# A change to a kernel

A Trainium2 kernel in raw Bass. Each change is traced through the code before it is run; then its result is given, and at the end why.

## The inputs

From the reference program:

~~~python
D_MODEL = 1024
BATCH = 1
SEQ = 512
DEPTH = 2
N_MIXERS = 2
Q_BLOCK = 128
NORM_EPS = 1e-6
FOX_HEADS = 16
FOX_HEAD_DIM = D_MODEL // FOX_HEADS
FOX_WIDTH = FOX_HEADS * FOX_HEAD_DIM
MLA_HEADS = 16
MLA_NOPE_DIM = 64
MLA_ROPE_DIM = 32
MLA_V_DIM = 64
MLA_Q_RANK = 384
MLA_KV_RANK = 256
ROPE_BASE = 10000.0
D_FF = 2816
CONV_WIDTH = 3
N_FOX_LAYERS = (DEPTH + 1) // 2
N_MLA_LAYERS = DEPTH // 2
kernel_name = 'hybrid_fox_mla_convffn_adaln'
_drawn_inputs = setup_inputs
def setup_inputs(seed: int = 0) -> dict:
    key = jax.random.key(seed)
    ks = jax.random.split(key, 20)
    D = D_MODEL
    nrm = jax.random.normal
    f32 = jnp.float32
    x = nrm(ks[0], (BATCH, SEQ, D), f32)
    c = nrm(ks[1], (BATCH, D), f32)
    ada_w = nrm(ks[2], (DEPTH, 2, D, 3 * D), f32) * D ** -0.5
    ada_b = 0.02 * nrm(ks[3], (DEPTH, 2, 3 * D), f32)
    fox_w_in = nrm(ks[4], (N_FOX_LAYERS, D, 3 * FOX_WIDTH + FOX_HEADS), f32) * D ** -0.5
    fox_w_in = fox_w_in.at[..., 3 * FOX_WIDTH:].multiply(0.1)
    fox_b_f = jnp.linspace(2.0, 6.0, FOX_HEADS, dtype=f32)[None, :] + 0.1 * nrm(ks[5], (N_FOX_LAYERS, FOX_HEADS), f32)
    fox_w_o = nrm(ks[6], (N_FOX_LAYERS, FOX_WIDTH, D), f32) * FOX_WIDTH ** -0.5
    mla_w_a = nrm(ks[7], (N_MLA_LAYERS, D, MLA_Q_RANK + MLA_KV_RANK + MLA_ROPE_DIM), f32) * D ** -0.5
    mla_g_q = 1.0 + 0.02 * nrm(ks[8], (N_MLA_LAYERS, MLA_Q_RANK), f32)
    mla_g_kv = 1.0 + 0.02 * nrm(ks[9], (N_MLA_LAYERS, MLA_KV_RANK), f32)
    mla_w_uq = nrm(ks[10], (N_MLA_LAYERS, MLA_Q_RANK, MLA_HEADS * (MLA_NOPE_DIM + MLA_ROPE_DIM)), f32) * MLA_Q_RANK ** -0.5
    mla_w_ukv = nrm(ks[11], (N_MLA_LAYERS, MLA_KV_RANK, MLA_HEADS * (MLA_NOPE_DIM + MLA_V_DIM)), f32) * MLA_KV_RANK ** -0.5
    mla_w_o = nrm(ks[12], (N_MLA_LAYERS, MLA_HEADS * MLA_V_DIM, D), f32) * (MLA_HEADS * MLA_V_DIM) ** -0.5
    ffn_w_in = nrm(ks[13], (DEPTH, D, 2 * D_FF), f32) * D ** -0.5
    ffn_conv_w = nrm(ks[14], (DEPTH, CONV_WIDTH, 2 * D_FF), f32) * CONV_WIDTH ** -0.5
    ffn_conv_b = 0.02 * nrm(ks[15], (DEPTH, 2 * D_FF), f32)
    ffn_w_out = nrm(ks[16], (DEPTH, D_FF, D), f32) * D_FF ** -0.5
    final_g = 1.0 + 0.02 * nrm(ks[17], (D,), f32)
    return {'x': x, 'c': c, 'ada_w': ada_w, 'ada_b': ada_b,
            'fox_w_in': fox_w_in, 'fox_b_f': fox_b_f, 'fox_w_o': fox_w_o,
            'mla_w_a': mla_w_a, 'mla_g_q': mla_g_q, 'mla_g_kv': mla_g_kv,
            'mla_w_uq': mla_w_uq, 'mla_w_ukv': mla_w_ukv, 'mla_w_o': mla_w_o,
            'ffn_w_in': ffn_w_in, 'ffn_conv_w': ffn_conv_w, 'ffn_conv_b': ffn_conv_b,
            'ffn_w_out': ffn_w_out, 'final_g': final_g}
def setup_inputs(seed=0):
    import zlib
    import numpy as np
    out = dict(_drawn_inputs(seed))
    spreads = {}
    factors = {'mla_g_q': 8.0, 'mla_g_kv': 8.0, 'ffn_conv_b': 3.645, 'final_g': 2.886}
    for name, (base, spread) in spreads.items():
        noise = np.random.default_rng([zlib.crc32(name.encode()), seed]).standard_normal(out[name].shape)
        drawn = base * np.exp(spread * noise) if base else spread * noise
        out[name] = jnp.asarray(drawn.astype(out[name].dtype))
    for name, factor in factors.items():
        out[name] = (out[name] * factor).astype(out[name].dtype)
    return out
~~~

## The kernel

This version passes the check below. Parts that the changes do not touch are left out, as marked.

~~~python
from contextlib import ExitStack
import numpy as np
import concourse.bass as bass
from concourse import mybir
F32 = mybir.dt.float32
F32R = mybir.dt.float32r
BF16 = mybir.dt.bfloat16
ALU = mybir.AluOpType
ACT = mybir.ActivationFunctionType
AX = mybir.AxisListType
P = 128
D = 1024
DT = D // P
S = 512
QB = S // P
HEADS = 16
HD = 64
# ... lines 18 to 23 left out
FFT = FF // P
DOWN_K = (8, 7, 7)
SUBS = 4
MODT = 3 * DT
EPS = 1e-6
FOX_SCALE = float(HD) ** -0.5
# ... lines 30 to 68 left out
GK = AW // D
FIRST = ((D, 2 * P), (D + 2 * P, 2 * P), (D + 4 * P, 4 * P), (0, 4 * P), (4 * P, 4 * P))
BLOCKS = len(FIRST)
# ... lines 72 to 116 left out
def build(nc, x, c, ada_w, ada_b, fox_w_in, fox_b_f, fox_w_o, mla_w_a, mla_g_q, mla_g_kv,
          mla_w_uq, mla_w_ukv, mla_w_o, ffn_w_in, ffn_conv_w, ffn_conv_b, ffn_w_out, final_g,
          rope, out):
    with ExitStack() as ctx:
        def sb(name, shape, dt):
            return ctx.enter_context(nc.sbuf_tensor(name, shape, dt))
        def sem(name):
            return ctx.enter_context(nc.semaphore(name))
# ... lines 125 to 154 left out
        mod = sb("mod", [P, SUBS, MODT], F32)
# ... lines 156 to 161 left out
        pick_all = sb("pick_all", [P, 1], F32)
        f_bias = sb("f_bias", [HEADS, 1], F32)
        x_ssq = sb("x_ssq", [P, QB], F32)
        shift_c = sb("shift_c", [P, 2], F32)
# ... lines 166 to 173 left out
        SC = [bank(f"sc{i}") for i in range(2)]
        TR = [bank(f"tr{i}") for i in range(2)]
# ... lines 176 to 187 left out
        def raw_tile(n):
            if isinstance(n, int) and n < 2:
                return (mid, soft)[n][:, 12 * S:14 * S].rearrange("p (t q) -> p t q", q=P)
            return raw[:, n % 2, :, :]
# ... lines 192 to 219 left out
        def tr_half(bk):
            return TR[bk][:, 0:QB * HD].rearrange("p (k d) -> p k d", d=HD)
# ... lines 222 to 231 left out
        def pbank(w, par):
            return (T_FOX + 3 * par + w) % 2
        def ccol(l, tap, f):
            return conv[:, l, tap, f:f + 1] if isinstance(f, int) else conv[:, l, tap, bass.ds(f, 1)]
        prob = [tmp[:, 0, :], tmp[:, 1, :], tmp[:, 5, :], diag[:, :]]
        vT = tmp[:, 2, :]
        fga = [tmp[0:HEADS, i, :] for i in (0, 1, 2, 3, 2)]
        F_PSUM = OV[0]
        hpre = [tmp[:, 2 + i, :] for i in range(2)]
        sqb = [tmp[:, i, :] for i in range(2)]
        squares = ada_w_sb[:, 1, D:2 * D]
        rb_sb = diag[:, :]
        def first(i):
            return isinstance(i, int) and i == 0
        def turned_unit(i, s):
            return None if first(i) and s < 2 else s - 2
        def took_p(r):
            return r - (r + 6) // FOX_TR
        def took_v(r):
            return (r + 6) // FOX_TR
        def mla_p(x):
            return x + 1 - (x + 4) // MLA_TR
        def mla_v(x):
            return (x + 4) // MLA_TR
        raw_in = [sem(f"raw_in{i}") for i in range(2)]
        first_in = [sem(f"first_in{i}") for i in range(2)]
        w_hi = sem("w_hi")
        w_lo = sem("w_lo")
        mm = sem("mm")
        ev_a = sem("ev_a")
        ev_d = sem("ev_d")
        u_hi = sem("u_hi")
        u_lo = sem("u_lo")
        z_t = sem("z_t")
        z_s = sem("z_s")
        z_c = sem("z_c")
        c_acc = sem("c_acc")
        c_p = sem("c_p")
        c_s = sem("c_s")
        vec_in = sem("vec_in")
        conv_in = sem("conv_in")
        rest_in = sem("rest_in")
        rope_in = sem("rope_in")
        consts = sem("consts")
        pc = sem("pc")
        cols_t = sem("cols_t")
        cols_r = sem("cols_r")
        x_in = [sem(f"x_in{i}") for i in range(QB)]
        x_t = sem("x_t")
        x_e = sem("x_e")
        ada_in = [sem(f"ada_in{i}") for i in range(2)]
        ada_used = sem("ada_used")
        ada_acc = sem("ada_acc")
        ada0_in = [[sem(f"ada0_in{i}_{h}") for h in range(2)] for i in range(BLOCKS)]
        f_in = sem("f_in")
        f_hi = sem("f_hi")
        f_lo = sem("f_lo")
        f_mm = sem("f_mm")
        pick_ok = sem("pick_ok")
        block_row = sem("block_row")
        block_sb = sem("block_sb")
        block_cols = sem("block_cols")
        first_hi = sem("first_hi")
        first_lo = sem("first_lo")
# ... lines 296 to 301 stand in the diff
        row_sb = sem("row_sb")
        rows_d = sem("rows_d")
        gate_sb = sem("gate_sb")
        gate_cols = sem("gate_cols")
        gate_ok = sem("gate_ok")
        ada_cols = sem("ada_cols")
        mod_pre = sem("mod_pre")
        mod_ok = sem("mod_ok")
        sil = sem("sil")
        sq = sem("sq")
        ssq_s = sem("ssq_s")
        mean = sem("mean")
        dev = sem("dev")
        rstd = sem("rstd")
        rb = sem("rb")
        pre = sem("pre")
        h_hi = sem("h_hi")
        h_lo = sem("h_lo")
        cn_pre = sem("cn_pre")
        cn_hi = sem("cn_hi")
        cn_lo = sem("cn_lo")
        fg_d = sem("fg_d")
        fg_a = sem("fg_a")
        cum_ok = sem("cum_ok")
        score = sem("score")
        nmax_s = sem("nmax_s")
        expd = sem("expd")
        rinv_s = sem("rinv_s")
        pn = sem("pn")
        tr_r = sem("tr_r")
        p_out = sem("p_out")
        v_out = sem("v_out")
        pv = sem("pv")
        o_hi = sem("o_hi")
        o_lo = sem("o_lo")
        kr = sem("kr")
        kr_own = sem("kr_own")
        kr_twin = sem("kr_twin")
        tap = sem("tap")
        silu_s = sem("silu_s")
        gate_s = sem("gate_s")
        g_hi = sem("g_hi")
        g_lo = sem("g_lo")
        z_a = sem("z_a")
        z_tap = sem("z_tap")
        z_d = sem("z_d")
        fin = sem("fin")
        fin_t = sem("fin_t")
        fin_e = sem("fin_e")
        fin_d = sem("fin_d")
        out_s = sem("out_s")
        xs = [tmp[:, 2 * i:2 * i + 2, :].rearrange("p a s -> p (a s)") for i in range(2)] + \
             [ada_w_sb[:, 0, i * D:(i + 1) * D] for i in range(2)]
        stage = tmp[:, 4:6, :].rearrange("p a (j q) -> p (a j) q", q=P)
        def first_w(b):
            n = FIRST[b][1]
            if b < FIRST_SCALES:
                at = DT * (FIRST[b][0] - D)
                return first_scale[:, at:at + DT * n].rearrange("p (t n) -> p t n", n=n)
            return (mid, soft)[b - FIRST_SCALES][:, 0:DT * n].rearrange("p (t n) -> p t n", n=n)
        row_w = rows[:, 0:S]
        row_g = rows[:, S:S + GW]
        def block_psum(b):
            return SC[b % 2][:, 0:FIRST[b][1]]
        def block_turned(b):
            return TR[b % 2][:, 0:FIRST[b][1] // P]
        taps_in = soft[:, S:S + 8 * P].rearrange("p (j q) -> p j q", q=P)
        def fin_bank(f, t):
            if f == 0:
                return (SC + TR)[t]
# ... lines 372 to 384 left out
        def _(sp):
# ... lines 386 to 398 left out
            def ada_load(p):
# ... lines 400 to 409 left out
                else:
                    k0 = g * GK * P
                    to = ada_tiles(p)
                    src = w[k0:k0 + GK * P, 2 * D:3 * D].rearrange("(t p) n -> p t n", p=P)
                sp.dma_start(to, src).then_inc(ada_in[p % 2], 16)
            def rows_out(n):
# ... lines 416 to 421 left out
                else:
# ... lines 423 to 425 left out
                    to, row, done = mod_in[:, 0:2 * DT], row_w, ada_cols
# ... lines 427 to 435 left out
            def first_weight(j):
                sp.dma_start(raw_tile(j), fox[:, j * D:j * D + P].rearrange("(t p) n -> p t n", p=P)
                             ).then_inc(first_in[j], 16)
            for b in range(BLOCKS):
                c0, n = FIRST[b]
                for h in range(2):
                    k0 = h * (DT // 2)
                    sp.dma_start(first_w(b)[:, k0:k0 + DT // 2, :],
                                 ada_w[0, 0][k0 * P:(k0 + DT // 2) * P, c0:c0 + n].rearrange("(t p) n -> p t n", p=P)
# ... lines 445 to 457 left out
            sp.wait_ge(block_row, BLOCKS)
# ... lines 459 to 485 left out
            def mlp(l):
# ... lines 487 to 499 left out
                def down(i, j):
                    k0 = sum(DOWN_K[:j % 3]) * P
# ... lines 502 to 504 left out
                    load(C_DOWN[l] + j, kt, ffn_w_out[l][k0:k0 + kt * P, m:m + P] if isinstance(i, int) else
                         ffn_w_out[l][k0:k0 + kt * P, bass.ds(m, P)])
# ... lines 507 to 556 left out
        def _(pool):
# ... lines 558 to 578 left out
            def shift_sum(n0, side, k):
# ... lines 580 to 584 left out
                pool.tensor_tensor(prod[:, :, :], raw[:, n0 % 2, 0:DT, :],
                                   mod[:, k, 0:DT].rearrange("p (t o) -> p t o", o=1).broadcast_to([P, DT, P]),
# ... lines 587 to 604 left out
        def _(act):
            def split(n0, i=0, per=0):
# ... lines 607 to 614 left out
                act.activation(wh[:, n0 % 2, 0:kt, :], (raw_tile(n0) if not per else raw[:, n0 % 2, :, :])[:, 0:kt, :], ACT.Copy).then_inc(w_hi, 1)
# ... lines 616 to 622 left out
            def high(k, kt):
                act.wait_ge(pre, DT * k + kt + 1)
                act.activation(h_tile(k, kt, True), hpre[kt % 2] if k else first_pre(kt), ACT.Identity, bias=mod[:, k, kt:kt + 1]).then_inc(h_hi, 1)
            def z_take(j, n, C, T):
                act.wait_ge(c_acc, C_SUM[n] + 2 * SUM_OPS)
                act.wait_ge(mm, C + j + 1)
                act.activation(z_tile(j), PJ[(T + j) % 2][:, :], ACT.Copy).then_inc(z_t, 1)
            def modulated_late(k, n, C, T):
# ... lines 631 to 640 left out
                act.activation(shift_c[:, :], SC[1][:, 0:2], ACT.Copy).then_inc(c_s, 1)
            def z_shift(j, n):
                act.wait_ge(c_s, U_MOD[n] + 2)
                act.activation(z_tile(j), z_tile(j), ACT.Identity, bias=shift_c[:, j:j + 1]).then_inc(z_c, 1)
                act.wait_ge(z_c, 2 * (U_MOD[n] - 1) + j + 1)
            def block_take(b):
                act.wait_ge(block_row, b + 1)
                if b:
                    act.wait_ge(block_cols, b)
                act.activation(row_w[:, 0:FIRST[b][1]], block_psum(b), ACT.Copy).then_inc(block_sb, 1)
            def first_high(kt):
                act.activation(first_u(kt, True), xT[:, kt, :], ACT.Identity, scale=mod[:, 0, DT + kt:DT + kt + 1]
                               ).then_inc(first_hi, 1)
            def first_z(j):
                act.wait_ge(mm, j + 1)
                act.activation(z_tile(j), PJ[(T_FOX + j) % 2][:, :], ACT.Copy, scale=(FOX_SCALE, 1.0)[j]
                               ).then_inc(z_t, 1)
            act.wait_ge(cols_t, 1)
            act.activation(cols[:, :], TR[0][:, 0:V_ROWS], ACT.Copy).then_inc(cols_r, 1)
            act.wait_ge(cols_r, 1)
            act.activation(csil[:, :], cols[:, V_C:V_C + DT], ACT.Silu).then_inc(sil, 1)
            act.wait_ge(consts, 6)
            sqrt_table(0)
            for t in range(QB):
                act.wait_ge(x_in[t], 16)
                if t:
                    act.wait_ge(sq, t)
                act.activation(squares, xs[t], ACT.Square, accum_out=x_ssq[:, t:t + 1]).then_inc(sq, 1)
                act.wait_ge(x_t, 2 * t + 1)
                act.activation(xT[:, 0:4, t * P:(t + 1) * P], SC[0][:, :], ACT.Copy).then_inc(x_e, 1)
            act.wait_ge(sq, QB)
            act.activation(stat[:, 0, :], x_ssq[:, :], ACT.Sqrt, bias=eps[:, 0:1], scale=1.0 / D).then_inc(dev, 1)
            act.wait_ge(x_e, QB)
            act.wait_ge(x_ev, QB)
            block_take(0)
            split(C_FOX)
            act.wait_ge(block_ok, 1)
            first_high(0)
            first_high(1)
            act.wait_ge(rb, 1)
            act.activation(rb_sb, OV[1][:, :], ACT.Copy).then_inc(rb_copy, 1)
            block_take(1)
            act.wait_ge(block_ok, 2)
            first_high(2)
            first_high(3)
            act.activation(early[:, 7:8], eps[:, 0:1], ACT.Exp)
            act.wait_ge(f_in, 16)
            act.activation(f_wh[:, :, :], f_raw[:, :, :], ACT.Copy).then_inc(f_hi, 1)
            block_take(2)
            split(C_FOX + 1)
            act.wait_ge(block_ok, 3)
            for kt in range(4, DT):
                first_high(kt)
            block_take(3)
            first_z(0)
            act.wait_ge(block_ok, 4)
            for kt in range(4):
                high(0, kt)
            block_take(4)
            split(C_FOX + 2)
            act.wait_ge(block_ok, 5)
            for kt in range(4, DT):
                if kt == DT - 2:
                    act.wait_ge(f_bias_s, 1)
# ... lines 705 to 711 stand in the diff
                               ).then_inc(ev_a, 1)
            def fox_k(n, par):
                act.wait_ge(mm, n + 1)
                act.activation(k_tile(gh, par), PJ[pbank(1, par)][:, :], ACT.Copy).then_inc(ev_a, 1)
            def fox_v(n, par):
                act.wait_ge(mm, n + 1)
                act.activation(vT[:, 0:S // 2], PJ[pbank(2, par)][:, 0:S // 2], ACT.Copy).then_inc(ev_a, 1)
            act.wait_ge(fg_a, 1)
# ... lines 720 to 728 stand in the diff
                act.activation(to, z_tile(j), ACT.Identity, bias=shift_c[:, j:j + 1]).then_inc(ev_a, 1)
            act.activation(early[:, 7:8], eps[:, 0:1], ACT.Exp)
            split(C_FOX + 3)
            act.wait_ge(fg_d, 5)
            act.activation(cum[HD:HD + 3 * HEADS, :], cum[0:3 * HEADS, :].bitcast(F32), ACT.Copy).then_inc(cum_ok, 1)
            act.wait_ge(cols_t, 2)
            act.activation(conv[:, :, :, :], TR[1][:, 0:16 * FFT], ACT.Copy).then_inc(cols_r, 1)
            def mod_rows(k):
                act.wait_ge(ada_used, summed(G_ROWS[k]))
                if k > 1:
                    act.wait_ge(ada_cols, 16 * (k - 1))
                act.activation(row_w, (OV[1] if k == 1 else SC[0])[:, :], ACT.Copy).then_inc(row_sb, 1)
            def gate_rows(k):
                act.wait_ge(ada_used, summed(G_GATE[k]))
                if k:
                    act.wait_ge(gate_cols, 16 * k)
                act.activation(row_g, (SC[1] if k else OV[1])[:, 0:GW], ACT.Copy).then_inc(gate_sb, 1)
            def rows_take(n):
                is_gate, k = ADA_GROUPS[n]
                if is_gate:
                    gate_rows(k)
                else:
                    mod_rows(k)
            def exp(u, unit, b):
                nc_ = (b + 1) * P
                act.wait_ge(nmax_s, unit + 1)
                act.activation(prob[u % 4][:, 0:nc_], SC[u % 2][:, 0:nc_], ACT.Exp,
                               bias=nmax[:, u % 8:u % 8 + 1], accum_out=rsum[:, u % 8:u % 8 + 1]
                               ).then_inc(expd, 1)
            def turned(h, b, r, bk):
                act.wait_ge(tr_r, r + 1)
                act.activation(pt32(h, b), TR[bk][:, 0:(b + 1) * P].rearrange("p (k q) -> p k q", q=P), ACT.Copy
                               ).then_inc(p_out, 1)
            def pair_take(t, done=0):
                act.wait_ge(pv, t * 2 + (2 * done + 2))
                act.activation(tile(gh, t), OV[0][:, :], ACT.Copy).then_inc(o_hi, 1)
            def fox_step(i, w, fill, nxt):
                j, d = divmod(w, 4)
                R = i * (2 * FOX_TR) + R_FOX
                n0 = C_FOX + 3 * (j + 1)
                if w < 8:
                    for s in halves(w):
                        exp(s, i * 16 + (U_FOX + s), d)
                if w or not first(i):
                    for v in halves(w - 1):
                        turned(v % 2, v % 8 // 2, R + fox_turn(v), fox_turn(v) % 2)
                if (d == 1 and (j or not first(i))) or w == 8:
                    pair_take(i * 2 + (j - 1))
                if w < 8 and d == 0:
                    split_after(n0 - 1, i, 6, nxt)
                    fox_v(i * 6 + (n0 - 1), j)
                if fill and d == 1:
                    split_after(n0, i, 6, nxt)
                    fox_q(i * 6 + n0, 1 - j)
                if fill and d == 2:
                    split_after(n0 + 1, i, 6, nxt)
                    fox_k(i * 6 + (n0 + 1), 1 - j)
            def split_after(n0, i, per, nxt):
                act.wait_ge(mm, i * per + (n0 + 1))
                if nxt is None:
                    split(n0 + 2, i, per)
                else:
                    split(nxt + n0 + 2)
# ... lines 792 to 801 left out
            def latents_hi(n, done):
                for j in range(n):
                    act.wait_ge(cn_pre, done + j + 1)
                    act.activation(ckv_tile(gh, j) if n == KVRT else hh[:, j, :],
                                   z_tile(j) if n == KVRT else tmp[:, j, :], ACT.Copy).then_inc(cn_hi, 1)
            def residual(m, tile0, norm_n, j):
# ... lines 808 to 811 left out
                if norm_n in U0:
# ... lines 813 to 815 left out
                    s1 = mod[:, k, DT + m:DT + m + 1] if isinstance(m, int) else mod[:, k, bass.ds(m + DT, 1)]
                    act.activation(u_tile(norm_n, m, True), src, ACT.Identity, scale=s1).then_inc(u_hi, 1)
# ... lines 818 to 836 left out
            def mlp(l, norm_n):
                C, T = C_UP[l], T_UP[l]
                def pair(i, par, nxt):
                    m = i * 2 + par
                    for side, y in ((0, tmp[:, par, :]), (1, tmp[:, 2 + par, :])):
# ... lines 842 to 844 left out
                        act.activation(y, PJ[(T + j) % 2][:, :], ACT.Identity, bias=ccol(l, 3, f),
                                       scale=ccol(l, 2, f)).then_inc(ev_a, 1)
# ... lines 847 to 851 left out
                act.activation(tmp[:, 1, :], PJ[T % 2][:, :], ACT.Identity, bias=ccol(l, 3, 1),
                               scale=ccol(l, 2, 1)).then_inc(ev_a, 3)
                for side in range(2):
                    act.wait_ge(z_s, 2 * l + side + 3)
                    z_shift(side, 5 if l else 1)
                    act.activation(tmp[:, 2 * side, :], z_tile(side), ACT.Identity, bias=ccol(l, 3, side * FFT),
                                   scale=ccol(l, 2, side * FFT)).then_inc(z_a, 1)
                split_after(C + 3, 0, 4, None)
                act.activation(tmp[:, 3, :], PJ[(T + 1) % 2][:, :], ACT.Identity, bias=ccol(l, 3, 1 + FFT),
                               scale=ccol(l, 2, 1 + FFT)).then_inc(ev_a, 1)
# ... lines 862 to 932 left out
            def mla_nope(n_q, par, taken=1):
                act.wait_ge(mm, n_q + 1)
                act.activation(q32(par)[0:HD, :], PJ[T_MLA % 2][0:HD, :], ACT.Copy, scale=MLA_SCALE
                               ).then_inc(ev_a, taken)
            def mla_take_v(n_kv):
                act.wait_ge(mm, n_kv + 1)
                act.activation(vT[0:HD, :], PJ[(T_MLA + 1) % 2][HD:P, :], ACT.Copy).then_inc(ev_a, 1)
# ... lines 940 to 944 left out
            act.activation(k32(0)[MQ:P, :], k32(0)[HD:MQ, :], ACT.Copy).then_inc(kr_own, 1)
# ... lines 946 to 982 left out
            for f in range(2):
                for t in (1, 3):
                    act.wait_ge(fin_t, fin_done(f, t))
                    act.activation(xs[t][:, f * S:(f + 1) * S], fin_bank(f, t)[:, :], ACT.Identity,
                                   scale=stat[:, 1, t:t + 1]).then_inc(fin_e, 1)
        @block.vector
        def _(dve):
            def f32(ap):
                return ap.bitcast(F32)
            def split(n0, i=0, per=0):
                kt = chunk_k(n0)
                dve.wait_ge(w_hi, i * per + (n0 + 1))
                dve.tensor_tensor(wl[:, n0 % 2, 0:kt, :], (raw_tile(n0) if not per else raw[:, n0 % 2, :, :])[:, 0:kt, :],
# ... lines 996 to 1001 left out
            def shift_scale(k):
                dve.wait_ge(ada_cols, 16 * k)
                dve.tensor_tensor(mod[:, k, 0:2 * DT], mod_in[:, 0:2 * DT],
# ... lines 1005 to 1007 left out
                dve.tensor_scalar(mod[:, k, DT:2 * DT], mod[:, k, DT:2 * DT], 1.0, None, ALU.add
                                  ).then_inc(mod_ok, 1)
            def gate(k):
                dve.wait_ge(gate_cols, 16 * (k + 1))
                dve.tensor_tensor(mod[:, k, 2 * DT:MODT], mod_in[:, 2 * DT:MODT],
# ... lines 1013 to 1057 left out
            def block_mod(b):
                first, n = FIRST[b][0] // P, FIRST[b][1] // P
                dve.wait_ge(block_cols, b + 1)
                dve.scalar_tensor_tensor(out=mod[:, 0, first:first + n], in0=block_turned(b),
                                         scalar=1.0 if b < FIRST_SCALES else 0.0, in1=cols[:, V_B + first:V_B + first + n],
                                         op0=ALU.add, op1=ALU.add).then_inc(block_ok, 1)
            def modulated(k, norm_n, late=None):
# ... lines 1065 to 1069 left out
                def low(kt):
                    dve.wait_ge(h_hi, DT * k + kt + 1)
                    dve.scalar_tensor_tensor(out=h_tile(k, kt, False), in0=hpre[kt % 2], scalar=mod[:, k, kt:kt + 1],
# ... lines 1073 to 1078 left out
                for kt in range(DT):
                    if kt >= 2:
                        dve.wait_ge(h_lo, DT * k + kt - 1)
                    dve.scalar_tensor_tensor(out=hpre[kt % 2], in0=xT[:, kt, :],
                                             scalar=mod[:, k, DT + kt:DT + kt + 1], in1=OV[1][:, :],
# ... lines 1084 to 1091 left out
                    split(late + 3)
                    scaled(0)
                    scaled(1)
            def first_lows(kts):
                for kt in kts:
                    dve.wait_ge(first_hi, kt + 1)
                    dve.scalar_tensor_tensor(out=first_u(kt, False), in0=xT[:, kt, :], scalar=mod[:, 0, DT + kt:DT + kt + 1],
                                             in1=f32(first_u(kt, True)), op0=ALU.mult, op1=ALU.subtract
                                             ).then_inc(first_lo, 1)
            def first_pres(kts):
                for kt in kts:
                    dve.scalar_tensor_tensor(out=first_pre(kt), in0=xT[:, kt, :], scalar=mod[:, 0, DT + kt:DT + kt + 1],
                                             in1=OV[1][:, :], op0=ALU.mult, op1=ALU.mult).then_inc(pre, 1)
            def z_scaled(j):
                dve.wait_ge(z_t, j + 1)
                dve.tensor_tensor(z_tile(j), z_tile(j), OV[1][:, :], ALU.mult).then_inc(z_s, 1)
            def h_lows(kts):
                for kt in kts:
                    dve.wait_ge(h_hi, kt + 1)
                    dve.scalar_tensor_tensor(out=h_tile(0, kt, False), in0=first_pre(kt), scalar=mod[:, 0, kt:kt + 1],
                                             in1=f32(h_tile(0, kt, True)), op0=ALU.add, op1=ALU.subtract
                                             ).then_inc(h_lo, 1)
            for t in range(QB):
                dve.wait_ge(x_t, 2 * t + 2)
                dve.tensor_copy(xT[:, 4:DT, t * P:(t + 1) * P], SC[1][:, :].rearrange("p (k q) -> p k q", q=P)
                                ).then_inc(x_ev, 1)
            dve.wait_ge(consts, 6)
            dve.tensor_tensor(pick[:, :], ident[:, 0:P:HD], ident[:, HD // 2:P:HD], ALU.add).then_inc(pick_ok, 1)
            dve.wait_ge(pick_ok, 1)
            dve.tensor_tensor(pick_all[:, :], pick[:, 0:1], pick[:, 1:2], ALU.add).then_inc(pick_ok, 1)
            norm(0)
            dve.wait_ge(x_e, QB)
            dve.wait_ge(x_ev, QB)
            block_mod(0)
            split(C_FOX)
            dve.wait_ge(block_ok, 1)
            first_lows((0, 1))
            block_mod(1)
            dve.wait_ge(block_ok, 2)
            first_lows((2, 3))
            dve.wait_ge(rb, 1)
            first_pres((0, 1))
            dve.wait_ge(f_hi, 1)
            dve.tensor_tensor(f_wl[:, :, :], f_raw[:, :, :], f32(f_wh[:, :, :]), ALU.subtract).then_inc(f_lo, 1)
            block_mod(2)
            split(C_FOX + 1)
            dve.wait_ge(block_ok, 3)
            first_lows(range(4, DT))
            first_pres(range(2, DT - 1))
            block_mod(3)
            z_scaled(0)
            dve.wait_ge(f_mm, 1)
            dve.wait_ge(rb_copy, 1)
            dve.tensor_tensor(fga[0], F_PSUM[0:HEADS, :], rb_sb[0:HEADS, :], ALU.mult).then_inc(fg_d, 1)
            first_pres((DT - 1,))
            dve.wait_ge(block_ok, 4)
            h_lows(range(4))
            split(C_FOX + 2)
            block_mod(4)
            dve.wait_ge(block_ok, 5)
            dve.wait_ge(rest_in, 16)
            dve.wait_ge(f_shift, 1)
            dve.tensor_tensor(f_bias[:, :], SC[1][0:HEADS, 0:1], bf_sb[:, :], ALU.add).then_inc(f_bias_s, 1)
            dve.wait_ge(f_bias_s, 1)
# ... lines 1156 to 1162 stand in the diff
                                         in1=f32(q_tile(gh, par)), op0=ALU.mult, op1=ALU.subtract
                                         ).then_inc(ev_d, 1)
            def fox_k(n_tile, par):
                dve.wait_ge(ev_a, n_tile + 1)
                dve.tensor_tensor(k_tile(gl, par), PJ[pbank(1, par)][:, :], f32(k_tile(gh, par)), ALU.subtract
                                  ).then_inc(ev_d, 1)
            def fox_v(n_tile, par):
                dve.wait_ge(ev_a, n_tile + 1)
                dve.tensor_copy(vT[:, S // 2:S], PJ[pbank(2, par)][:, S // 2:S]).then_inc(ev_d, 1)
# ... lines 1172 to 1177 stand in the diff
            dve.wait_ge(fg_d, 4)
            dve.tensor_tensor(cum[32:32 + HEADS, :], fga[0], f32(cum[0:HEADS, :]), ALU.subtract).then_inc(fg_d, 1)
            for j, to, hi in ((0, q_tile(gl, 0), q_tile(gh, 0)), (1, k_tile(gl, 0), k_tile(gh, 0))):
                dve.wait_ge(ev_a, j + 1)
                dve.scalar_tensor_tensor(out=to, in0=z_tile(j), scalar=shift_c[:, j:j + 1], in1=f32(hi),
                                         op0=ALU.add, op1=ALU.subtract).then_inc(ev_d, 1)
            split(C_FOX + 3)
            def maximum(u, unit, b):
                nc_ = (b + 1) * P
                dve.wait_ge(score, unit + 1)
                dve.tensor_reduce(nmax[:, u % 8:u % 8 + 1], SC[u % 2][:, 0:nc_], AX.X, ALU.max, negate=True
                                  ).then_inc(nmax_s, 1)
            def normalise(u, unit, b):
                nc_ = (b + 1) * P
                c = slice(u % 8, u % 8 + 1)
                dve.wait_ge(expd, unit + 1)
                dve.reciprocal(rinv[:, c], rsum[:, c]).then_inc(rinv_s, 1)
                dve.wait_ge(rinv_s, unit + 1)
                dve.tensor_scalar(prob[u % 4][:, 0:nc_], prob[u % 4][:, 0:nc_], rinv[:, c], None,
                                  ALU.mult).then_inc(pn, 1)
            def pair_take(t, done=0):
                dve.wait_ge(o_hi, t + (done + 1))
                dve.tensor_tensor(tile(gl, t), OV[0][:, :], f32(tile(gh, t)), ALU.subtract).then_inc(o_lo, 1)
            def fox_step(i, w, fill, nxt):
                j, d = divmod(w, 4)
                R = i * (2 * FOX_TR) + R_FOX
                n0 = C_FOX + 3 * (j + 1)
                t0 = i * 6 + (T_FOX + 3 * (j + 1))
                if w < 8:
                    for s in halves(w):
                        maximum(s, i * 16 + (U_FOX + s), d)
                    for s in halves(w):
                        normalise(s, i * 16 + (U_FOX + s), d)
                if w < 8 and d == 1:
                    dve.wait_ge(tr_r, R + (FOX_TR * j + 3))
                    dve.tensor_copy(v32, TR[FOX_TR * j % 2][:, :]).then_inc(v_out, 1)
                if (d == 1 and (j or not first(i))) or w == 8:
                    pair_take(i * 2 + (j - 1))
                if w < 8 and d == 0:
                    split_after(n0 - 1, i, 6, nxt)
                    fox_v(t0 - 1, j)
                if fill and d == 1:
                    split_after(n0, i, 6, nxt)
                    fox_q(t0, 1 - j)
                if fill and d == 2:
                    split_after(n0 + 1, i, 6, nxt)
                    fox_k(t0 + 1, 1 - j)
            last = PAIRS // 2 - 1
            for i in range(last):
                for w in range(8):
                    fox_step(i, w, True, None)
                    fox_ada(8 * i + w)
            for w in range(9):
                fox_step(last, w, w < 4, 6 * last)
                fox_ada(8 * last + w)
            def xtile(m):
                return xT[:, m, :] if isinstance(m, int) else xT[:, bass.ds(m, 1), :]
            def residual(m, j, tile_n, bk, k, norm_n):
                add(m, bk, k)
                square_add(m, j, tile_n, norm_n)
            def add(m, bk, k):
                g = mod[:, k, 2 * DT + m:2 * DT + m + 1] if isinstance(m, int) else \
                    mod[:, k, bass.ds(m + 2 * DT, 1)]
                dve.scalar_tensor_tensor(out=xtile(m), in0=PJ[bk][:, :], scalar=g, in1=xtile(m),
                                         op0=ALU.mult, op1=ALU.add).then_inc(ev_d, 1)
            def u_low(m, norm_n):
                k = U_MOD[norm_n]
                s1 = mod[:, k, DT + m:DT + m + 1] if isinstance(m, int) else mod[:, k, bass.ds(m + DT, 1)]
# ... lines 1246 to 1510 left out
        def _(pe):
# ... lines 1512 to 1549 left out
            def norm_late(n, tile_n, C, T):
# ... lines 1551 to 1565 left out
                for side in range(2):
                    ins = pe.matmul(SC[1][:, side:side + 1], shift_w[:, side, :], ones[:, 0:1], start=True, stop=True)
# ... lines 1568 to 1577 left out
            def ada_sum(n):
# ... lines 1579 to 1588 left out
                to = OV[1] if n < 2 else SC[1] if is_gate else SC[0]
# ... lines 1590 to 1605 left out
            pe.transpose(TR[0][:, 0:V_ROWS], stage[0:V_ROWS, 0, :], ident[0:V_ROWS, 0:V_ROWS]).then_inc(cols_t, 1)
            for t in range(QB):
                pe.wait_ge(x_in[t], 16)
                for f in range(2):
                    if t:
                        pe.wait_ge(x_ev if f else x_e, t)
                    for q in range(4):
                        kt = 4 * f + q
                        ins = pe.transpose(SC[f][:, q * P:(q + 1) * P], xs[t][:, kt * P:(kt + 1) * P],
                                           ident[:, :])
                    ins.then_inc(x_t, 1)
            def block_rows(b):
                if b >= 2:
                    pe.wait_ge(block_sb, b - 1)
                for k0 in range(0, DT, 4):
                    pe.wait_ge(ada0_in[b][k0 // 4], 16)
                    for q in range(4):
                        ins = pe.matmul(block_psum(b)[32 * q:32 * q + 1, :], csil[:, k0 + q:k0 + q + 1],
                                        first_w(b)[:, k0 + q, :], start=k0 == 0, stop=k0 == DT - 4)
                ins.then_inc(block_row, 1)
            def turn_block(b):
# ... lines 1627 to 1629 left out
                for j in range(FIRST[b][1] // P):
                    ins = pe.matmul(block_turned(b)[:, j:j + 1], row_w[:, j * P:(j + 1) * P], pick_all[:, :],
                                    start=True, stop=True)
                ins.then_inc(block_cols, 1)
# ... lines 1634 to 1640 left out
                pe.wait_ge(first_lo, kt + 1)
                for term in range(3):
                    ins = pe.matmul(F_PSUM[0:HEADS, :], (f_wl if term == 2 else f_wh)[:, kt, :],
                                    (first_u_l if term == 1 else first_u_h)(kt), start=kt == 0 and term == 0,
                                    stop=kt == DT - 1 and term == 2)
                if kt == DT - 1:
                    ins.then_inc(f_mm, 1)
            def first_product(j, kt):
                pe.wait_ge(first_lo, kt + 1)
                product(C_FOX + j, 0, 0, 3 * kt, 3 * kt + 3, first_u_h, first_u_l, PJ[(T_FOX + j) % 2])
            def constants_products(count):
                for _ in range(count):
                    pe.matmul(PJ[1][:, :], sel[:, 0, :], sel[:, 0:QB, :], start=True, stop=True)
            def first_shift(to, weight, kt):
                ins = pe.matmul(to, weight, mod[:, 0, kt:kt + 1], start=kt == 0, stop=kt == DT - 1)
                return ins
            def taps():
                pe.wait_ge(conv_in, 16 * 8)
                for j in range(8):
                    ins = pe.transpose(TR[1][:, j * 2 * FFT:(j + 1) * 2 * FFT],
                                       taps_in[0:2 * FFT, j, :], ident[0:2 * FFT, 0:2 * FFT])
                ins.then_inc(cols_t, 1)
            def f_shift_sum():
                pe.wait_ge(block_ok, BLOCKS)
                pe.wait_ge(block_sb, BLOCKS)
                for kt in range(DT):
                    ins = first_shift(SC[1][0:HEADS, 0:1], f_raw[:, kt, :], kt)
                ins.then_inc(f_shift, 1)
            pe.wait_ge(sil, 1)
            pe.wait_ge(x_e, QB)
            pe.wait_ge(x_ev, QB)
            pe.wait_ge(pc, 11)
            constants_products(1)
            block_rows(0)
            spread(0)
            pe.wait_ge(pick_ok, 2)
            turn_block(0)
            constants_products(4)
            first_product(0, 0)
            block_rows(1)
            first_product(0, 1)
            turn_block(1)
            constants_products(3)
            first_product(0, 2)
            first_product(0, 3)
            block_rows(2)
            f_product(0)
            turn_block(2)
            for kt in range(1, 4):
                f_product(kt)
            for kt in range(4, DT):
                first_product(0, kt)
                f_product(kt)
                if kt == 5:
                    block_rows(3)
                if kt == 6:
                    turn_block(3)
            first_product(1, 0)
            block_rows(4)
            first_product(1, 1)
            first_product(1, 2)
            turn_block(4)
            first_product(1, 3)
            f_shift_sum()
# ... lines 1705 to 1717 stand in the diff
            def scores(u, unit, par, b):
                nc_ = (b + 1) * P
                sc = SC[u % 2][:, 0:nc_]
                pe_wait_used(unit)
                q = slice(b * P, (b + 1) * P)
                pe.matmul(sc, q32(par)[:, q], k32(par)[:, 0:nc_], start=True, stop=False)
                pe.matmul(SC[u % 2][:, b * P:nc_], ident_b[:, :], mask_b[:, :], start=False, stop=True
                          ).then_inc(score, 1)
            def pair_scores(unit, pair, par, b):
                nc_ = (b + 1) * P
                q = slice(b * P, nc_)
                pe_wait_used(unit)
                pe_wait_used(unit + 1)
                for term in range(3):
                    for h in range(2):
                        pe.matmul(SC[h][:, 0:nc_], q_tile(gl if term == 2 else gh, par)[rows_of(h), q],
                                  k_tile(gl if term == 1 else gh, par)[rows_of(h), 0:nc_],
                                  start=term == 0, stop=False)
                for h in range(2):
                    pe.matmul(SC[h][:, 0:nc_], sel[rows_of(h), pair, :], cum[rows_of(h), 0:nc_], start=False, stop=False)
                for h in range(2):
                    pe.matmul(SC[h][:, q], ident_b[:, :], mask_b[:, :], start=False, stop=True).then_inc(score, 1)
            def pe_wait_used(unit):
                if not isinstance(unit, int) or unit >= 2:
                    pe.wait_ge(expd, unit - 1)
            def turn(u, unit, r, bk, h, b):
                pe.wait_ge(pn, unit + 1)
                for kb in range(b + 1):
                    ins = pe.transpose(TR[bk][:, kb * P:(kb + 1) * P] if h == 0 else
                                       TR[bk][:, (b - kb) * P:(b - kb + 1) * P],
                                       prob[u % 4][:, kb * P:(kb + 1) * P], ident[:, :])
                ins.then_inc(tr_r, 1)
            def mla_free(t, x):
                if not first(t) or x >= 2:
                    if (x - 2) % MLA_TR == 1:
                        pe.wait_ge(v_out, t * 2 + (V_MLA + mla_v(x - 2)))
                    else:
                        pe.wait_ge(p_out, t * 8 + (P_MLA + mla_p(x - 2)))
            def fox_free(r):
                if r >= 2:
                    if (r - 2) % FOX_TR == 2:
                        pe.wait_ge(v_out, took_v(r - 1))
                    else:
                        pe.wait_ge(p_out, took_p(r - 1))
            def pair_weighted(t, each, done_p=0, done_v=0):
                pe.wait_ge(p_out, t * 8 + (done_p + 8))
                pe.wait_ge(v_out, t * each + (done_v + each))
                for kb in range(QB):
                    for h in range(2):
                        o = pt_off(h, kb, kb)
                        ins = pe.matmul(OV[0][rows_of(h), kb * P:S],
                                        v32_half(h)[:, kb, :],
                                        soft[:, o:o + S - kb * P], start=kb == 0, stop=kb == QB - 1)
                        if kb == QB - 1:
                            ins.then_inc(pv, 1)
            EARLY = {C_FOXO: 3 * (DT - 1) + 12, C_MLAO: 3 * (DT - 1) + 12}
            def g_h(kt):
                return tile(gh, kt)
            def g_l(kt):
                return tile(gl, kt)
            def out_fill(C, T, done, each, lo, hi):
                for n in range(lo, min(hi, EARLY[C])):
                    j, at = divmod(n, 3 * (DT - 1))
# ... lines 1781 to 1794 left out
            def fox_step(i, w, fill, early):
# ... lines 1796 to 1822 left out
                if w < 8 and d == 1:
                    pe.wait_ge(ev_d, t0)
                    fox_free(R + (FOX_TR * j + 2))
                    for q in range(QB):
                        ins = pe.transpose(TR[FOX_TR * j % 2][:, q * P:(q + 1) * P],
# ... lines 1828 to 1858 left out
            def mlp(l):
# ... lines 1860 to 1877 left out
                def down(i, j):
                    k0 = sum(DOWN_K[:j % 3])
                    if j % 3 == 0:
                        bank_free(i * 2 + (T_DOWN[l] + j // 3))
                    pe.wait_ge(g_lo, FFT * l + k0 + DOWN_K[j % 3])
                    product(C_DOWN[l] + j, i, 6, 0, 3 * DOWN_K[j % 3], lambda kt: tile(gh, k0 + kt),
                            lambda kt: tile(gl, k0 + kt), PJ[(T_DOWN[l] + j // 3) % 2],
# ... lines 1885 to 1936 left out
            def mla_step(t, s, fill):
# ... lines 1938 to 1964 left out
                if s < 8 and b == 2:
                    for q in range(QB):
                        ins = pe.transpose(TR[(R_MLA + MLA_TR * j + 1) % 2][:, q * HD:(q + 1) * HD],
# ... lines 1968 to 2017 left out
~~~

## The check

Each version is built for the chip and then run in the instruction-level simulator with its race detector on. The run must end, and the outputs must be finite and agree with the reference within bounds. A version can fail by a data race, a semaphore race, a deadlock, NaN or inf, wrong values, a read of memory that it has not written, or a refusal by the build. The simulator fills memory that was never written with NaN and refuses most reads of bytes that still belong to an earlier tile.

## Change 1, to the kernel above

~~~diff
--- before.py
+++ after.py
@@ -296,6 +296,8 @@
         f_shift = sem("f_shift")
         f_bias_s = sem("f_bias_s")
         qk_shift = sem("qk_shift")
+        qk_row = sem("qk_row")
+        qk_row_sb = sem("qk_row_sb")
         rb_copy = sem("rb_copy")
         x_ev = sem("x_ev")
         block_ok = sem("block_ok")
@@ -705,7 +707,6 @@
                     act.wait_ge(fg_d, 1)
                     act.activation(fga[2], fga[0], ACT.Abs, bias=f_bias[:, 0:1]).then_inc(fg_a, 1)
                 high(0, kt)
-            first_z(1)
             def fox_q(n, par):
                 act.wait_ge(mm, n + 1)
                 act.activation(q_tile(gh, par), PJ[pbank(0, par)][:, :], ACT.Copy, scale=FOX_SCALE
@@ -720,9 +721,13 @@
             act.activation(fga[3], fga[2], ACT.Exp, scale=-1.0).then_inc(fg_a, 1)
             act.wait_ge(fg_a, 2)
             act.activation(fga[4], fga[3], ACT.Ln, bias=ones[0:HEADS, 0:1]).then_inc(fg_a, 1)
+            act.wait_ge(qk_row, 1)
+            act.wait_ge(block_cols, BLOCKS)
+            act.activation(row_w[:, 0:2 * P], SC[0][:, 0:2 * P], ACT.Copy).then_inc(qk_row_sb, 1)
+            first_z(1)
             act.wait_ge(qk_shift, 1)
-            act.activation(shift_c[:, 0:1], SC[0][:, 0:1], ACT.Copy, scale=FOX_SCALE).then_inc(c_s, 1)
-            act.activation(shift_c[:, 1:2], SC[0][:, 1:2], ACT.Copy).then_inc(c_s, 1)
+            act.activation(shift_c[:, 0:1], TR[0][:, 0:1], ACT.Copy, scale=FOX_SCALE).then_inc(c_s, 1)
+            act.activation(shift_c[:, 1:2], TR[0][:, 1:2], ACT.Copy).then_inc(c_s, 1)
             act.wait_ge(c_s, 2)
             for j, to in ((0, q_tile(gh, 0)), (1, k_tile(gh, 0))):
                 act.wait_ge(z_s, j + 1)
@@ -1156,7 +1161,6 @@
             dve.wait_ge(fg_d, 1)
             dve.tensor_scalar(fga[1], fga[0], f_bias[:, 0:1], 0.0, ALU.add, ALU.min).then_inc(fg_d, 1)
             h_lows(range(4, DT))
-            z_scaled(1)
             def fox_q(n_tile, par):
                 dve.wait_ge(ev_a, n_tile + 1)
                 dve.scalar_tensor_tensor(out=q_tile(gl, par), in0=PJ[pbank(0, par)][:, :], scalar=FOX_SCALE,
@@ -1172,6 +1176,7 @@
             dve.wait_ge(fg_d, 2)
             dve.wait_ge(fg_a, 3)
             dve.tensor_tensor_scan(fga[0], fga[4], fga[1], 0.0, ALU.add, ALU.subtract).then_inc(fg_d, 1)
+            z_scaled(1)
             dve.wait_ge(fg_d, 3)
             dve.wait_ge(pc, 11)
             dve.tensor_copy(cum[0:HEADS, :], fga[0]).then_inc(fg_d, 1)
@@ -1705,13 +1710,20 @@
             for kt in range(4, DT):
                 first_product(1, kt)
             for j in range(2):
-                for kt in range(DT):
-                    ins = first_shift(SC[0][:, j:j + 1], raw_tile(j)[:, kt, :], kt)
-            ins.then_inc(qk_shift, 1)
+                for k0 in range(0, DT, 4):
+                    for q in range(4):
+                        ins = pe.matmul(SC[0][32 * q:32 * q + 1, j * P:(j + 1) * P], mod[:, 0, k0 + q:k0 + q + 1],
+                                        raw_tile(j)[:, k0 + q, :], start=k0 == 0, stop=k0 == DT - 4)
+            ins.then_inc(qk_row, 1)
             pe.wait_ge(z_t, 1)
             for kt in range(DT):
                 pe.wait_ge(h_lo, kt + 1)
                 product(C_FOX + 2, 0, 0, 3 * kt, 3 * kt + 3, h_h, h_l, PJ[(T_FOX + 2) % 2])
+                if kt == 0:
+                    pe.wait_ge(qk_row_sb, 1)
+                    for j in range(2):
+                        ins = pe.matmul(TR[0][:, j:j + 1], row_w[:, j * P:(j + 1) * P], pick_all[:, :], start=True, stop=True)
+                    ins.then_inc(qk_shift, 1)
             taps()
             pe.wait_ge(cum_ok, 1)
             pe.wait_ge(pc, 11)
~~~

### Trace

1. Hunks in order.
   - Two semaphores are added, `qk_row` and `qk_row_sb`.
   - ACT: `first_z(1)` leaves its place after the `high` loop.
   - ACT: after the Ln come a wait on `qk_row`, a wait on `block_cols`, a copy `SC[0][:, 0:256]` to `row_w`, then `first_z(1)`. `shift_c` is now read from `TR[0]`.
   - DVE: `z_scaled(1)` moves from after `h_lows(range(4, DT))` to after the scan.
   - PE: sixteen matmuls with `mod` stationary write rows into `SC[0]`. Inside the `C_FOX + 2` loop at kt 0, two turning matmuls go to `TR[0]` and increment `qk_shift`.

2. Arithmetic of the row form. For j = 0, k0 = 0, q = 0..3, the stationary operand is `mod[:, 0, q:q+1]` (one column) and the moving operand `raw_tile(0)[:, q, :]` (128 columns). Outputs are partitions 0, 32, 64, 96, columns 0:128. k0 = 4 adds tiles 4..7. For j = 1 the columns are 128:256. Row 32q then holds the sum over tiles q and q+4. The turn computes `row_w.T @ pick_all`. `pick` sums ident columns 0 and 32, and columns 64 and 96, so `pick_all` is one at exactly 0, 32, 64, 96. All eight tiles are counted once, and the output is [128, 1] per j. The old form gave the same column, with `FOX_SCALE` applied to j = 0 at the copy, as now.

3. Does a start flag clear a live group? By the Trainium skill's PSUM page, `first_mm` clears the bank over the quadrants written. The four q groups lie in four quadrants, so they do not disturb each other. For j = 1 the start clears the j = 0 bits, but group j = 0 received its k0 = 4 matmuls already; the data stays. Closed. The two turning matmuls each have start and stop, so clearing between them costs nothing.

4. The copy reads all 128 partitions, and only four are written by the new matmuls. Were the others written? The x transposes write `SC[0]` in columns 0:512 on all partitions, four times. Values there are finite, and `pick_all` multiplies them by zero. `row_w` is written on all partitions by the same copy. No NaN arises.

5. Who last used `SC[0]` before the row matmuls? Block 4 uses `block_psum(4)`, which is `SC[0]`, read by `block_take(4)`, the fifth `block_sb`. `f_shift_sum` has `pe.wait_ge(block_sb, BLOCKS)` earlier on PE. The same function waits `block_ok` 5, so all of `mod[:, 0, 0:DT]` is written (blocks 3 and 4 cover shift tiles 0..7). Closed. The raw tiles are the ones the old loop read at this place; ACT took tile 1 in `split(C_FOX + 1)`, and product 1, which needs `w_hi` of that split, precedes on PE.

6. Is `row_w` free? Its last reader is `turn_block(4)`, which makes `block_cols` 5; ACT waits `block_cols` at `BLOCKS` = 5. Its next writer is `mod_rows(1)`, which waits on no `ada_cols`. Can it overwrite before the new PE read ends? It comes later on the ACT queue than `act.wait_ge(qk_shift, 1)`, and `qk_shift` sits on the last turning matmul. The matmuls complete in program order, so both reads are done.

7. `TR[0]`: block 4 turned into `TR[0]`, read by `block_mod(4)`, giving `block_ok` 5, waited by PE. ACT reads columns 0 and 1 after `qk_shift`. Next PE work is products into `PJ` and `taps()` into `TR[1]`, hence another bank. The next `TR[0]` writes are fox turns. A probability turn needs `pn`, behind an exp issued on ACT after its `c_s` 2 wait. The v transpose needs `ev_d` at t0, three beyond `T_FOX`, whose q and k increments follow ACT's `ev_a`, themselves after that `c_s` wait. No collision with the ACT reads.

8. `SC[0]` after the row matmuls: PE writes `PJ` and, only after `qk_row_sb` 1, `TR[0]`. The ACT copy out of `SC[0]` is thus finished long before the first `pair_scores`. Closed by the `qk_row_sb` wait.

9. Could the new waits form a cycle? PE at kt = 0 needs `h_lo` 1, then `qk_row_sb`. ACT reaches the copy after:
   - `high(0, 7)`, needing `pre` 8, issued by DVE before `h_lows`;
   - `f_bias_s` 1, from DVE after `f_shift`, which PE increments before the row matmuls;
   - `fg_d` 1, needing `f_mm`, earlier on PE and complete after kt 7.
   Then Exp and Ln need only `fg_a`. `qk_row` and `block_cols` 5 are earlier on PE. The copy runs, then PE continues. None of these needs a later PE instruction.

10. DVE side. `z_scaled(1)` waits `z_t` 2. The scan before it waits `fg_a` 3, already issued before ACT's `qk_row` wait. `first_z(1)` waits `mm` 2, from `first_product(1, 7)`, before the row matmuls. ACT afterwards waits `z_s` 2, and only later `fg_d` 5, which DVE makes after `z_scaled(1)`. No cycle.

11. Delayed users: `first_z(1)` reads `PJ[(T_FOX + 1) % 2]`, and product 2 uses the other bank, which `z_t` 1 frees. Product 3 is in the fox steps, past scores that need the q and k tiles, and those need `z_s` 2. `z_scaled(1)` reads `OV[1]`; the next PE writes there are `ada_sum`, and `cum_ok` 1, waited by PE, follows `fg_d` 5, which DVE issues after `z_scaled(1)`. The definition of `z_tile` is left out, but its lifetime only begins later and ends at the same reads.

12. Operand rules: `row_w` and `pick_all` feed a matmul just as in `turn_block`, widths 128 and 256 fit one bank, and output partitions 0/32/64/96 are legal column starts. ACT reads PSUM legally. `c_s` still reaches 2 here, `z_t`, `z_s` and `qk_shift` keep their totals. The two new semaphores are each incremented once and waited at 1. The total printed stays well below 256.

13. Weighing: no fault emerges. The riskiest new access is the ACT write of `row_w` between the block-4 turn and the new turn. It is closed by `act.wait_ge(block_cols, BLOCKS)` before, and by `qk_row_sb` and `qk_shift` after. The forecast is a pass, with residual doubt on left-out SP and Pool waits.

Verdict before the run: it passes the check (chance of passing: 88 in 100).

### Result

The version passed the check.

## Why change 1 passed

A near version failed with a data race:

~~~text
PsumBankConflict: PSUM bank conflict (core 0): PE WRITE(tr1) and the earlier Activation READ(tr1) both use PSUM bank 5, partitions 0-31, and nothing orders them: the earlier instruction is Activation instruction #47 and engine PE is only synchronized with Activation instructions through #42.
Prior Instruction I-886 : ACT Activation out=[dt.float32@shift_c_set+1:[[2, 128], [1, 1]]] in=[dt.float32@tr1_set+1:[[512, 128], [1, 1]], 0, 1, 0] func=ActivationFunctionType.Copy  update:S[c_s]++1
[cut]
~~~

From that version to this one:

~~~diff
--- before.py
+++ after.py
@@ -708,8 +708,4 @@
                     act.activation(fga[2], fga[0], ACT.Abs, bias=f_bias[:, 0:1]).then_inc(fg_a, 1)
                 high(0, kt)
-            act.wait_ge(qk_row, 1)
-            act.wait_ge(block_cols, BLOCKS)
-            act.activation(row_w[:, 0:2 * P], SC[0][:, 0:2 * P], ACT.Copy).then_inc(qk_row_sb, 1)
-            first_z(1)
             def fox_q(n, par):
                 act.wait_ge(mm, n + 1)
@@ -726,7 +722,11 @@
             act.wait_ge(fg_a, 2)
             act.activation(fga[4], fga[3], ACT.Ln, bias=ones[0:HEADS, 0:1]).then_inc(fg_a, 1)
+            act.wait_ge(qk_row, 1)
+            act.wait_ge(block_cols, BLOCKS)
+            act.activation(row_w[:, 0:2 * P], SC[0][:, 0:2 * P], ACT.Copy).then_inc(qk_row_sb, 1)
+            first_z(1)
             act.wait_ge(qk_shift, 1)
-            act.activation(shift_c[:, 0:1], TR[1][:, 0:1], ACT.Copy, scale=FOX_SCALE).then_inc(c_s, 1)
-            act.activation(shift_c[:, 1:2], TR[1][:, 1:2], ACT.Copy).then_inc(c_s, 1)
+            act.activation(shift_c[:, 0:1], TR[0][:, 0:1], ACT.Copy, scale=FOX_SCALE).then_inc(c_s, 1)
+            act.activation(shift_c[:, 1:2], TR[0][:, 1:2], ACT.Copy).then_inc(c_s, 1)
             act.wait_ge(c_s, 2)
             for j, to in ((0, q_tile(gh, 0)), (1, k_tile(gh, 0))):
@@ -1162,5 +1162,4 @@
             dve.tensor_scalar(fga[1], fga[0], f_bias[:, 0:1], 0.0, ALU.add, ALU.min).then_inc(fg_d, 1)
             h_lows(range(4, DT))
-            z_scaled(1)
             def fox_q(n_tile, par):
                 dve.wait_ge(ev_a, n_tile + 1)
@@ -1178,4 +1177,5 @@
             dve.wait_ge(fg_a, 3)
             dve.tensor_tensor_scan(fga[0], fga[4], fga[1], 0.0, ALU.add, ALU.subtract).then_inc(fg_d, 1)
+            z_scaled(1)
             dve.wait_ge(fg_d, 3)
             dve.wait_ge(pc, 11)
@@ -1723,5 +1723,5 @@
                     pe.wait_ge(qk_row_sb, 1)
                     for j in range(2):
-                        ins = pe.matmul(TR[1][:, j:j + 1], row_w[:, j * P:(j + 1) * P], pick_all[:, :], start=True, stop=True)
+                        ins = pe.matmul(TR[0][:, j:j + 1], row_w[:, j * P:(j + 1) * P], pick_all[:, :], start=True, stop=True)
                     ins.then_inc(qk_shift, 1)
             taps()
~~~

The delicate place is where the shift columns land. PE turns `row_w` into a PSUM bank and increments `qk_shift`. ACT then reads columns 0 and 1 into `shift_c`, and PE waits for neither read before `taps()`, which writes `TR[1]` after only `conv_in`, a DMA semaphore.

Here the matmuls write `TR[0]` and ACT reads `TR[0]`, so `taps()` works in another bank. The next printed wait on PE after `taps()` is `pe.wait_ge(cum_ok, 1)`. ACT increments `cum_ok` after `act.wait_ge(c_s, 2)`, so both reads are over before any fox step writes `TR[0]`.

The near version used `TR[1]` for the turn and for both reads. Its message names a PE write of tr1 against the ACT copy reading column 1 of tr1 into `shift_c`. The PE instruction is not named, but is likely a transpose in `taps()`. PE was synchronized with ACT only through #42. Counting back from #47, that is likely the `qk_row_sb` copy, with `first_z(1)`, Exp, Ln and the first `shift_c` copy between. The moves of the `row_w` copy, `first_z(1)` and `z_scaled(1)` order nothing between the `shift_c` reads and `taps()`; the change of bank removes the conflict without ordering them.

The rule is in the message and in the Trainium skill's PSUM page: two engines on one bank and quadrant must be ordered.

On a chip. No chip run of this version is shown, and a pass in the simulator leaves that open.

The trace in hindsight. The forecast was right. Step 7 decided it: it placed the turned columns in `TR[0]`, put `taps()` in `TR[1]`, and tied the later `TR[0]` writes to work after the `c_s` 2 wait. The printed `pe.wait_ge(cum_ok, 1)` closes the same point more directly. Step 13 ranked `row_w` as the riskiest access, though the near run shows the turn's bank was the fragile choice. Step 7's v transpose wait, step 11's place for product 3 and the lifetime of `z_tile` rest on left-out lines. The pass settles those doubts, and the left-out SP and Pool waits of step 13, for the simulator only.

To carry over. When a change moves a small matmul result to another PSUM bank, find the producer engine's next write to that bank and name the wait that puts it after the other engine's read.
